# A change to a kernel

A Trainium2 kernel in Tile. Each change is traced through the code before it is run; then its result is given, and at the end why.

## The inputs

From the reference program:

~~~python
D_MODEL = 2048
BATCH = 1
SEQ = 512
DEPTH = 1
GRID_W = 64
MIX_DIM = D_MODEL
CONV_DIM = MIX_DIM // 2
NA_HEADS = 16
NA_HEAD_DIM = 64
NA_DIM = NA_HEADS * NA_HEAD_DIM
CONV_K = 31
WIN_H = 8
WIN_W = 16
IN_COLS = 2 * CONV_DIM + 3 * NA_DIM
D_FF = 5632
FFN_K = 3
EPS = 1e-6
kernel_name = "hybrid_conformer_conv_natten_convffn"
_drawn_inputs = setup_inputs
def setup_inputs(seed: int = 0) -> dict:
    key = jax.random.key(seed)
    ks = jax.random.split(key, 18)
    L = DEPTH
    def nrm(k, shape, scale):
        return jax.random.normal(k, shape, jnp.float32) * scale
    return {
        "x": nrm(ks[0], (BATCH, SEQ, D_MODEL), 1.0),
        "attn_norm_g": 1.0 + nrm(ks[1], (L, D_MODEL), 0.02),
        "w_in": nrm(ks[2], (L, D_MODEL, IN_COLS), D_MODEL ** -0.5),
        "conv_dw_w": nrm(ks[3], (L, CONV_K, CONV_DIM), CONV_K ** -0.5),
        "conv_dw_b": nrm(ks[4], (L, CONV_DIM), 0.02),
        "conv_ln_g": 1.0 + nrm(ks[5], (L, CONV_DIM), 0.02),
        "conv_ln_b": nrm(ks[6], (L, CONV_DIM), 0.02),
        "rpb": nrm(ks[7], (L, NA_HEADS, 2 * WIN_H - 1, 2 * WIN_W - 1), 0.1),
        "conv_out_g": 1.0 + nrm(ks[8], (L, CONV_DIM), 0.02),
        "na_out_g": 1.0 + nrm(ks[9], (L, NA_DIM), 0.02),
        "w_out": nrm(ks[10], (L, MIX_DIM, D_MODEL), MIX_DIM ** -0.5),
        "ffn_norm_g": 1.0 + nrm(ks[11], (L, D_MODEL), 0.02),
        "w_up": nrm(ks[12], (L, D_MODEL, 2 * D_FF), D_MODEL ** -0.5),
        "ffn_dw_w": nrm(ks[13], (L, FFN_K, 2 * D_FF), FFN_K ** -0.5),
        "ffn_dw_b": nrm(ks[14], (L, 2 * D_FF), 0.02),
        "w_down": nrm(ks[15], (L, D_FF, D_MODEL), D_FF ** -0.5),
        "final_norm_g": 1.0 + nrm(ks[16], (D_MODEL,), 0.02),
    }
def setup_inputs(seed=0):
    import zlib
    import numpy as np
    out = dict(_drawn_inputs(seed))
    spreads = {}
    factors = {'conv_dw_b': 2.711,
     'conv_ln_g': 4.234,
     'conv_ln_b': 4.912,
     'conv_out_g': 5.575,
     'na_out_g': 5.259,
     'ffn_norm_g': 5.03,
     'ffn_dw_b': 5.051,
     'final_norm_g': 2.902}
    for name, (base, spread) in spreads.items():
        noise = np.random.default_rng([zlib.crc32(name.encode()), seed]).standard_normal(out[name].shape)
        drawn = base * np.exp(spread * noise) if base else spread * noise
        out[name] = __import__('jax').numpy.asarray(drawn.astype(out[name].dtype))
    for name, factor in factors.items():
        out[name] = (out[name] * factor).astype(out[name].dtype)
    return out
~~~

## The kernel

This version passes the check below.

~~~python
from contextlib import ExitStack, contextmanager, nullcontext
import numpy as np
import concourse.bass as bass
import concourse.tile as tile
from concourse import mybir
from concourse.masks import make_identity
from concourse._compat import with_exitstack
F32 = mybir.dt.float32
F32R = mybir.dt.float32r
AF = mybir.ActivationFunctionType
ALU = mybir.AluOpType
AX = mybir.AxisListType
P = 128
D = 2048
S = 512
GW = 64
CONV = 1024
HEADS = 16
DH = 64
NA = 1024
CK = 31
WH = 8
WW = 16
FF = 5632
EPS = 1e-6
KD = D // P
NC_ = CONV // P
NP_ = HEADS // 2
NF = FF // P
U = 8
PAD = CK // 2
BLK = 16
NB = GW // BLK
HG = 8
KEYS = ((0, 0), (1, 0), (1, 1), (0, 2))
WITHIN = ((0, 1, 2, 3), (1, 0, 3, 2))
H = S // 2
NK = NF // 2
KEEP = 4
NT = 75
NR = 9
AHEAD = 3
FAR = 8
NW = 4
WARM = 11
SOONER = 100
TAPS = 4
NEG = -1.0e30
TURN = (3, 2, 4, 5, 1, 0, 6)
FIRST = (3, 2, 5, 0)
TURN2 = (3, 0, 4, 1, 2, 6, 5)
Q = D // 2 // S
TAIL = 4
ROW = 2048
ORDER = "aaaqqaqaaaqqaqqq"
NORM_AT = 5
LATER = (5, 6)
RA_AFTER = 5
PCOLS = [("g1", KD), ("dww", NC_ * CK), ("dwb", NC_), ("lng", NC_), ("lnb", NC_), ("cog", NC_),
         ("nag", NC_), ("g2", KD), ("fww", 2 * NF * 3), ("fwb", 2 * NF)]
POFF = {}
_o = 0
for _n, _w in PCOLS:
    POFF[_n] = _o
    _o += _w
NPAR = _o
@with_exitstack
def layer(ctx: ExitStack, tc: tile.TileContext, xT, xn, w_0, w_in, w_out, w_up, w_down, par, tab, g3, out):
    nc = tc.nc
    consts = ctx.enter_context(tc.tile_pool(name="consts", bufs=1))
    wpool = ctx.enter_context(tc.tile_pool(name="w", bufs=3))
    tp = ctx.enter_context(tc.tile_pool(name="t", bufs=NT))
    sm = ctx.enter_context(tc.tile_pool(name="sm", bufs=2))
    dram = ctx.enter_context(tc.tile_pool(name="dram", bufs=1, space=bass.MemoryType.DRAM))
    psm = ctx.enter_context(tc.tile_pool(name="psm", bufs=3, space=bass.MemoryType.PSUM))
    psa = ctx.enter_context(tc.tile_pool(name="psa", bufs=1, space=bass.MemoryType.PSUM))
    @contextmanager
    def shifted(by):
        at = tc.cur_priority
        tc.cur_priority = max(at + by, 0)
        yield
        tc.cur_priority = at + (tc.cur_priority - max(at + by, 0))
    def t2(name, dt=F32):
        return tp.tile([P, S], dt, tag="t2k", name=name)
    def t4(shape, name):
        return wpool.tile(shape, F32, tag="raw", name=name, bufs=NR)
    prm = consts.tile([P, NPAR], F32, name="prm")
    g1 = consts.tile([P, KD], F32, name="g1")
    nc.scalar.dma_start(g1, par[:, :KD])
    cuts = (0, 1, 2, 4, 8, 12, 16)
    first = []
    for k0, k1 in zip(cuts[:3], cuts[1:4]):
        first.append(t2("we")[:, :2 * (k1 - k0) * P])
        nc.scalar.dma_start(first[-1], w_0[:, 2 * k0 * P:2 * k1 * P])
    def pc(name, i):
        o = POFF[name] + i
        return prm[:, o:o + 1]
    ones_r = consts.tile([P, P], F32R, name="ones")
    ones = ones_r.bitcast(F32)
    nc.vector.memset(ones, 1.0)
    idle = t2("idle")
    nc.scalar.activation(idle[:, :1], ones[:, :1], AF.Sqrt)
    ps = psm.tile([P, S], F32, tag="mm", name="warm")
    for _ in range(WARM):
        nc.tensor.matmul(ps[:, :P], ones, ones, start=True, stop=True)
    ident = consts.tile([P, P], F32, name="ident")
    make_identity(nc, ident)
    def raw_unit(src, n):
        raw = t4([P, U * P], "raw")
        return raw, nc.sync.dma_start(raw[:, :n], src)
    def parts(raw, n):
        hi = wpool.tile([P, U * P], F32R, tag="whi", name="whi", bufs=NW)
        lo = wpool.tile([P, U * P], F32R, tag="wlo", name="wlo", bufs=NW)
        with tc.issue_after(copies.pop().ins) if copies else nullcontext():
            i = nc.scalar.activation(hi[:, :n], raw[:, :n], AF.Copy)
        j = nc.vector.tensor_sub(lo[:, :n], raw[:, :n], hi[:, :n].bitcast(F32))
        with tc.issue_after(j.ins), shifted(600):
            for _ in range(min(len(taps), TAPS)):
                taps.pop(0)()
        return hi, lo, i, j
    def unit(src, n):
        return parts(raw_unit(src, n)[0], n)[:2]
    tight, taps, copies = [], [], []
    def group(ps, ws, ms, first, last):
        for k, ((hi, _, wk), (mh, ml)) in enumerate(zip(ws, ms)):
            hi = hi[:, wk * P:(wk + 1) * P]
            nc.tensor.matmul(ps, hi, mh, start=first and k == 0, stop=False)
            nc.tensor.matmul(ps, hi, ml, start=False, stop=False)
        for k, ((_, lo, wk), (mh, _)) in enumerate(zip(ws, ms)):
            i = nc.tensor.matmul(ps, lo[:, wk * P:(wk + 1) * P], mh, start=False, stop=last and k == len(ws) - 1)
        return i
    steps, asteps = [], []
    def tick(behind):
        for todo in (steps, asteps):
            while todo:
                try:
                    with tc.issue_after(behind.ins):
                        next(todo[0])
                    break
                except StopIteration:
                    todo.pop(0)
    plan, made = [], []
    def weights():
        at = weights.at
        weights.at += 1
        for i in range(at, min(at + 1 + FAR, len(plan))):
            if i in sums:
                sums.pop(i)()
        while len(made) < min(at + 1 + AHEAD, len(plan)):
            made.append(plan[len(made)]())
        return made[at]
    weights.at = 0
    sums = {}
    A11, A12, A21, A22 = range(4)
    wsum = {c: [dram.tile([P, U * P], F32, name=f"ws{c}_{k}") for k in range(NK)] for c in (1, 2, 4, 6)}
    jobs = [(c, k) for c in (1, 4, 2, 6) for k in range(NK)]
    open_job = []
    def behind(i, ins):
        tc.add_manual_dep(i.ins, ins.ins.name,
                          mybir.DependencyInfo(mybir.DependencyClass.Sync, mybir.DependencyReason.DATA),
                          reason="behind")
    def sum_ahead(ins):
        job = jobs.pop(0) if jobs else None
        if job:
            c, k = job
            a = {1: w_down[k, A22], 2: w_down[k, A21], 4: wsum[1][k], 6: wsum[4][k]}[c]
            behind(nc.gpsimd.dma_start(wsum[c][k], a), ins)
        if open_job:
            c, k = open_job.pop()
            nc.gpsimd.dma_start(wsum[c][k], w_down[k, {1: A21, 2: A11, 4: A11, 6: A12}[c]], accum_op=ALU.add,
                                max_dma_last_dim=ROW)
        if job:
            open_job.append(job)
    def split(src, g, name):
        h, l = t2(name + "h", F32R), t2(name + "l", F32R)
        nc.scalar.activation(h, src, AF.Copy, scale=g)
        nc.vector.scalar_tensor_tensor(l, src, g, h.bitcast(F32), op0=ALU.mult, op1=ALU.subtract)
        return h, l
    def sum_sq(acc, src, first, to=slice(0, S)):
        if first:
            nc.scalar.activation(acc, src, AF.Square)
        else:
            q = t2("sq")[:, to]
            nc.scalar.activation(q, src, AF.Square)
            nc.vector.tensor_add(acc, acc, q)
    def stat():
        if where:
            return psa.tile([P, S], F32, tag="tr", name="st", bufs=2)
        return psa.tile([P, 2, S], F32, tag="sc", name="st")[:, 0]
    where = []
    def root_steps(sums, n, name, bank=None):
        v, r, y = (sm.tile([P, S // P], F32, tag="rs" + c, name="rs" + c) for c in "vry")
        h = sm.tile([P, S // P], F32R, tag="rsh", name="rsh")
        nc.vector.tensor_scalar(v, sums, 1.0 / n, EPS, op0=ALU.mult, op1=ALU.add)
        nc.scalar.activation(r, v, AF.Sqrt)
        nc.vector.tensor_mul(y, r, r)
        nc.vector.tensor_add(y, y, v)
        nc.vector.reciprocal(y, y)
        nc.vector.scalar_tensor_tensor(y, y, 2.0, r, op0=ALU.mult, op1=ALU.mult)
        nc.vector.tensor_copy(h, y)
        nc.vector.tensor_sub(v, y, h.bitcast(F32))
        dg = [t2("dg", F32R) for _ in range(2)]
        for d, x in zip(dg, (h.bitcast(F32), v)):
            for i in range(S // P):
                nc.vector.tensor_scalar(d[:, i * P:(i + 1) * P], ident, x[:, i:i + 1], None, op0=ALU.mult)
        yield
        ps = bank() if bank else stat()
        for i in range(2):
            nc.tensor.matmul(ps, ones_r, dg[i], start=i == 0, stop=i == 1)
        res = t2(name)
        nc.scalar.activation(res, ps, AF.Copy)
        return res
    def rsqrt_steps(acc, n, name, bank=None):
        ps = stat()
        for i in range(S // P):
            nc.tensor.matmul(ps[:, i:i + 1], acc[:, i * P:(i + 1) * P], ones[:, 0:1], start=True, stop=True)
        return (yield from root_steps(ps[:, :S // P], n, name, bank))
    xs, x1 = [], []
    pin = tc.keep_in_program_order
    def split_x(k, x):
        h, l = t2("xh", F32R), t2("xl", F32R)
        pin(nc.scalar.activation(h, x, AF.Copy, scale=g1[:, k:k + 1]))
        pin(nc.vector.scalar_tensor_tensor(l, x, g1[:, k:k + 1], h.bitcast(F32), op0=ALU.mult, op1=ALU.subtract))
        xs.append((h, l))
    def piece(raw, k0, k1):
        if k1 - k0 > 2:
            raw, i = raw_unit(w_0[:, 2 * k0 * P:2 * k1 * P], 2 * (k1 - k0) * P)
            pin(i)
            w = parts(raw, 2 * (k1 - k0) * P)
        else:
            w = t2("weh", F32R)[:, :2 * (k1 - k0) * P], t2("wel", F32R)[:, :2 * (k1 - k0) * P]
            w += nc.scalar.activation(w[0], raw, AF.Copy), nc.vector.tensor_sub(w[1], raw, w[0].bitcast(F32))
        pin(w[2])
        pin(w[3])
        return k0, k1, w[0], w[1]
    pieces, early = [], []
    for k in range(2):
        x = t2("x")
        pin(nc.sync.dma_start(x, xT[0][:, k * S:(k + 1) * S]))
        split_x(k, x)
        pieces.append(piece(first[k], k, k + 1))
    for p, at in ((1, 2), (2, 3), (3, 0), (4, 4), (5, 0), (6, 5), (7, 0)):
        x = t4([P, 2 * S], "x")
        pin(nc.sync.dma_start(x, xT[p]))
        for k in range(2):
            split_x(2 * p + k, x[:, k * S:(k + 1) * S])
        if at:
            pieces.append(piece(first[2] if at == 2 else None, cuts[at], cuts[at + 1]))
    squares = sm.tile([P, S // P, 2], F32, tag="ss", name="ss")
    for u in range(2):
        raw, i = raw_unit(w_in[NC_ + 1, :, u * U * P:(u + 1) * U * P], U * P)
        pin(i)
        for t in range(2 * u, 2 * u + 2):
            for i in range(2):
                x = t4([P, D // 2], "xn")
                pin(nc.sync.dma_start(x, xn[t * P:(t + 1) * P, i * D // 2:(i + 1) * D // 2]))
                if t == 2 * u and i == 0:
                    w = parts(raw, U * P)
                    pin(w[2])
                    pin(w[3])
                    early.append(w[:2])
                pin(nc.scalar.activation(x, x, AF.Square, accum_out=squares[:, t, i:i + 1]))
    last = pin(nc.sync.dma_start(prm, par))
    for i in range(6):
        plan.append(lambda i=i: early[i - 4] if i > 3 else None)
    a_, q_ = iter(range(NC_)), iter(range(NP_))
    for step in ORDER:
        i = next(a_ if step == "a" else q_)
        for n in ((NC_ + i, i) if step == "a" else (2 * NC_ + j * NP_ + i for j in range(3))):
            for u in range(KD // U):
                plan.append(lambda n=n, u=u: unit(w_in[n, :, u * U * P:(u + 1) * U * P], U * P))
    del plan[6:12]
    for half in range(2):
        for d in range(KD):
            plan.append(lambda half=half, d=d: unit(w_out[half, d], U * P))
    rstd, late = [], []
    def stats1():
        for _ in range(3):
            yield
        sums = sm.tile([P, S // P], F32, tag="s1", name="s1")
        nc.vector.tensor_reduce(sums, squares, axis=AX.X, op=ALU.add)
        rstd.append((yield from root_steps(sums, D, "rstd1")))
    steps.append(stats1())
    def project(n):
        ps = psm.tile([P, S], F32, tag="mm", name="pj")
        for u in range(KD // U):
            w = weights()
            m = group(ps, [(*w, k) for k in range(U)], xs[u * U:(u + 1) * U], u == 0, u == KD // U - 1)
            tick(m)
            if weights.at > 6 and weights.at % 2:
                sum_ahead(m)
            while late:
                late.pop()()
        return ps
    ys, ypair = [], []
    def glu(i):
        pg, pv = project(NC_ + i), project(i)
        late.append(lambda: gated(i, pg, pv))
    def first_glu():
        two = [psa.tile([P, S], F32, tag="tr", name="pj", bufs=2) for _ in range(2)]
        for n, (k0, k1, hi, lo) in enumerate(pieces):
            if n > 1:
                weights()
            for k in range(k0, k1):
                for x in range(2):
                    for i, ps in enumerate(two):
                        o = (2 * (k - k0) + i) * P
                        nc.tensor.matmul(ps, hi[:, o:o + P], xs[k][x], start=k == x == 0, stop=False)
            for k in range(k0, k1):
                for i, ps in enumerate(two):
                    o = (2 * (k - k0) + i) * P
                    m = nc.tensor.matmul(ps, lo[:, o:o + P], xs[k][0], start=False, stop=k == KD - 1)
            if n > 1:
                tick(m)
        late.append(lambda: gated(0, *two))
    def gated(i, pg, pv):
        g = t2("gate")
        nc.vector.tensor_mul(g, pg, rstd[0])
        nc.scalar.activation(g, g, AF.Sigmoid)
        nc.vector.tensor_mul(g, g, rstd[0])
        h = t2("ch")
        nc.vector.tensor_mul(h, pv, g)
        if i % 2 == 0:
            ypair.append(t4([P, 2, S], "y"))
        y = ypair[-1][:, i % 2]
        def tap(j):
            o = POFF["dww"] + i * CK + j
            a, b = max(PAD - j, 0), S + min(PAD - j, 0)
            if j == PAD:
                nc.vector.tensor_scalar(y, h, prm[:, o:o + 1], pc("dwb", i), op0=ALU.mult, op1=ALU.add)
            else:
                nc.vector.scalar_tensor_tensor(y[:, a:b], h[:, a + j - PAD:b + j - PAD], prm[:, o:o + 1], y[:, a:b],
                                               op0=ALU.mult, op1=ALU.add)
        taps.extend(lambda j=j: tap(j) for j in [PAD] + [j for j in range(CK) if j != PAD])
        ys.append(y)
    ma, ra = [], []
    def group_a():
        yield
        while taps:
            yield
        acc = t2("acc")
        nc.vector.tensor_add(acc, ys[0], ys[1])
        for i in range(2, NC_):
            nc.vector.tensor_add(acc, acc, ys[i])
        yield
        ps = psa.tile([P, 2, S], F32, tag="sc", name="st")[:, 0]
        nc.tensor.matmul(ps, ones, acc, start=True, stop=True)
        mu = t2("mu")
        nc.vector.tensor_scalar(mu, ps, 1.0 / CONV, None, op0=ALU.mult)
        acc = t2("acc")
        for i in range(NC_):
            nc.vector.tensor_sub(ys[i], ys[i], mu)
            sum_sq(acc, ys[i], i == 0)
        yield
        yield
        r = yield from rsqrt_steps(acc, CONV, "rln")
        acc = t2("acc")
        for i in range(NC_):
            nc.vector.tensor_mul(ys[i], ys[i], r)
            nc.scalar.activation(ys[i], ys[i], AF.Silu, scale=pc("lng", i), bias=pc("lnb", i))
            ma.append(split(ys[i], pc("cog", i), "ma"))
        for i in range(NC_):
            sum_sq(acc, ys[i], i == 0)
        for _ in range(RA_AFTER):
            yield
        ra.append((yield from rsqrt_steps(acc, CONV, "ra",
                                          lambda: psa.tile([P, S], F32, tag="po", name="st"))))
    mb, rb = [], []
    acc_na = t2("accna")
    def grid(t, c0, w):
        return t.rearrange("p (r c) -> p r c", c=GW)[:, :, c0:c0 + w]
    def qkv(p):
        got = []
        for j, nm in enumerate("qkv"):
            ps = project(2 * NC_ + j * NP_ + p)
            if nm == "q":
                t = t2(nm)
                by = "p (r b c) -> p r b c"
                nc.vector.tensor_mul(t.rearrange("p (b r c) -> p r b c", b=NB, r=WH),
                                     ps.rearrange(by, b=NB, r=WH), rstd[0].rearrange(by, b=NB, r=WH))
            else:
                t = t2(nm)
                by = "p (r g c) -> p r g c"
                nc.vector.tensor_mul(t.rearrange("p (g r c) -> p r g c", g=2 * NB, r=WH),
                                     ps.rearrange(by, g=2 * NB, r=WH), rstd[0].rearrange(by, g=2 * NB, r=WH))
            if nm == "k":
                ks = t2("ks")
                at = "p (n s k) -> p n s k"
                for i, by in enumerate((slice(1, NB), slice(0, NB - 1))):
                    nc.scalar.activation(ks.rearrange(at, s=2, k=DH)[:, :NB - 1, i], t.rearrange(at, s=2, k=DH)[:, by, i],
                                         AF.Copy)
                t = t, ks
            got.append(t)
        return got
    def attend(p, q, ks, v):
        hps = [slice(j * DH, (j + 1) * DH) for j in range(2)]
        vt, soft = [], []
        def turned_v():
            ps = psa.tile([P, NB, P], F32, tag="po", name="trv")
            for c in range(NB):
                m = nc.tensor.transpose(ps[:, c, :], v[:, c * P:(c + 1) * P], ident)
                if c:
                    pin(m)
            vt.extend(t2("vt").rearrange("p (c k) -> p c k", c=NB) for _ in range(2))
            nc.scalar.activation(vt[0], ps, AF.Copy)
            for hp, by in zip(hps, (slice(1, NB), slice(0, NB - 1))):
                nc.scalar.activation(vt[1][hp, :NB - 1], ps[hp, by], AF.Copy)
        def scores(b0, both, more=False):
            for i in range(2):
                b = b0 + i
                for j, hp in enumerate(hps):
                    m = nc.tensor.matmul(both[j][:, i, :], q[hp, b * P:(b + 1) * P],
                                         ks[KEYS[b][0]][hp, KEYS[b][1] * P:][:, :2 * P],
                                         start=True, stop=True)
                    if more or i or j:
                        pin(m)
        def softmax(both):
            two = tabs.pop(0)
            for j in range(2):
                tb = two[:, j]
                s = t2("s").rearrange("p (i k) -> p i k", i=2)
                nc.vector.scalar_tensor_tensor(s, both[j], DH ** -0.5, tb, op0=ALU.mult, op1=ALU.add)
                nm = sm.tile([P, 2], F32, tag="nm", name="nm")
                nc.vector.tensor_reduce(nm, s, axis=AX.X, op=ALU.max, negate=True)
                su = sm.tile([P, 2], F32, tag="su", name="su")
                for i in range(2):
                    nc.scalar.activation(s[:, i], s[:, i], AF.Exp, bias=nm[:, i:i + 1], accum_out=su[:, i:i + 1])
                nc.vector.reciprocal(su, su)
                for i in range(2):
                    nc.scalar.activation(s[:, i], s[:, i], AF.Copy, scale=su[:, i:i + 1])
                soft.append(s)
        pts = []
        def turn(two, more=False):
            for j in range(2):
                s, ps = soft.pop(0), two[j]
                for i in range(2):
                    for ch in range(2):
                        m = nc.tensor.transpose(ps[:, 2 * i + ch, :], s[:, i, ch * P:(ch + 1) * P], ident)
                        if more or i or j or ch:
                            pin(m)
        def turned_p(two):
            for ps in two:
                pt = t2("pt").rearrange("p (c k) -> p c k", c=4)
                with shifted(-SOONER):
                    i = nc.scalar.activation(pt, ps, AF.Copy)
                pts.append(pt)
            copies[:] = [i]
        def values(po, b0, more=False):
            for i in range(2):
                b = b0 + i
                for ch in range(2):
                    for j in (1, 0):
                        hp = hps[j]
                        m = nc.tensor.matmul(grid(po, b * BLK, BLK)[hp], vt[KEYS[b][0]][:, KEYS[b][1] + ch, hp],
                                             pts[b0 + j][:, 2 * i + ch, :], start=(ch == 0), stop=(ch == 1))
                        if more or (i, ch, j) != (0, 0, 1):
                            pin(m)
        tabs = []
        def table(b0):
            tb = t4([P, 2, 2, 2 * P], "tab")
            i = nc.sync.dma_start(tb, tab[2 * p:2 * p + 2, :, b0 // 2:b0 // 2 + 2].rearrange("h p k c -> p h k c"))
            if p == 0:
                pin(i)
            tabs.append(tb)
        table(0)
        table(2)
        yield
        both = psa.tile([P, 2, 2, 2 * P], F32, tag="sc", name="sc")
        both = [both[:, j] for j in range(2)]
        more = [psa.tile([P, 2, 2 * P], F32, tag="tr", name="sc", bufs=2) for _ in range(2)]
        turned_v()
        scores(0, both, True)
        scores(2, more, True)
        softmax(both)
        softmax(more)
        for _ in range(4 if p in LATER else 3):
            yield
        both = psa.tile([P, 2, 4, P], F32, tag="sc", name="trp")
        both = [both[:, j] for j in range(2)]
        more = [psa.tile([P, 4, P], F32, tag="tr", name="trp", bufs=2) for _ in range(2)]
        turn(both)
        turn(more, True)
        turned_p(both + more)
        yield
        po = psa.tile([P, S], F32, tag="po", name="po")
        values(po, 0)
        values(po, 2, True)
        ao = t2("ao")
        nc.scalar.activation(ao, po, AF.Copy)
        mb.append(split(ao, pc("nag", p), "mb"))
        sum_sq(acc_na, ao, p == 0)
        yield
    p, n = -1, 0
    for step in ORDER:
        if step == "a":
            if n < 2:
                with tc.issue_after(last.ins):
                    glu(n) if n else first_glu()
            else:
                glu(n)
            n += 1
            continue
        p += 1
        steps.append(attend(p, *qkv(p)))
        if p == NORM_AT:
            asteps.append(group_a())
    x2 = []
    for d in range(KD):
        xk = t2("x2")
        nc.sync.dma_start(xk, xT[d // 2][:, d % 2 * S:(d % 2 + 1) * S])
        x2.append(xk)
    def out_half(m, read):
        for d in range(KD):
            w = weights()
            ps = psm.tile([P, S], F32, tag="mm", name="po2")
            i = group(ps, [(*w, k) for k in range(U)], m, True, True)
            tick(i)
            if d % 3 == 0:
                sum_ahead(i)
            read(d, ps)
    wait = []
    def norm_b():
        rb.append((yield from rsqrt_steps(acc_na, NA, "rna")))
    def read_a(d, ps):
        wait.append((d, ps))
        while ra and wait:
            d, ps = wait.pop(0)
            t = t2("oa")
            nc.vector.tensor_mul(t, ps, ra[0])
            nc.vector.tensor_add(x2[d], x2[d], t)
    steps.append(norm_b())
    assert len(ma) == NC_
    out_half(ma, read_a)
    assert not steps and not asteps and not wait
    acc2 = t2("acc2")
    xt = dram.tile([S // P, P, D], F32, name="xt")
    comb = [[] for _ in range(7)]
    def halves(src, c):
        t = t2("xc", F32R)
        nc.scalar.activation(t[:, :H], src, AF.Copy)
        nc.vector.tensor_sub(t[:, H:], src, t[:, :H].bitcast(F32))
        comb[c].append(t)
    def turned(d):
        ps = psa.tile([P, S // P, P], F32, tag="tr", name="trx", bufs=2)
        for t in range(S // P):
            nc.tensor.transpose(ps[:, t, :], x2[d][:, t * P:(t + 1) * P], ident)
        r = t2("xt").rearrange("p (t k) -> p t k", t=S // P)
        nc.scalar.activation(r, ps, AF.Copy, scale=1.0 if d < KD // 2 else -1.0)
        nc.scalar.dma_start(xt[:, :, d * P:(d + 1) * P].rearrange("t p k -> p t k"), r)
    def after(d, ps):
        t = t2("oa")
        nc.vector.tensor_mul(t, ps, rb[0])
        nc.vector.tensor_add(x2[d], x2[d], t)
        t = t2("b")
        nc.scalar.activation(t, x2[d], AF.Copy, scale=pc("g2", d))
        bs[d % 2] = t[:, :H], t[:, H:]
        if d % 2 == 0:
            return
        (b11, b12), (b21, b22) = bs
        t, u = t2("t"), t2("t")
        t1, t2_, t3, t4_ = t[:, :H], t[:, H:], u[:, :H], u[:, H:]
        halves(b11, 3)
        nc.vector.tensor_sub(t3, b22, b12)
        halves(t3, 2)
        nc.vector.tensor_sub(t1, b11, b12)
        nc.vector.scalar_tensor_tensor(t2_, b22, -1.0, t1, op0=ALU.mult, op1=ALU.subtract)
        halves(t2_, 4)
        halves(b21, 5)
        halves(t1, 1)
        nc.vector.scalar_tensor_tensor(t4_, t2_, -1.0, b21, op0=ALU.mult, op1=ALU.subtract)
        halves(t4_, 0)
        halves(b22, 6)
        for i in (d - 1, d):
            sum_sq(acc2, x2[i], i == 0)
        for i in (d - 2, d - 1):
            if i >= 0:
                turned(i)
    bs = [None, None]
    rstd2 = []
    fwn = consts.tile([P, 3 * NF], F32, name="fwn")
    nc.vector.tensor_scalar(fwn, prm[:, POFF["fww"] + 3 * NF:POFF["fww"] + 6 * NF], -1.0, None, op0=ALU.mult)
    def stats2():
        rstd2.append((yield from rsqrt_steps(acc2, D, "rstd2")))
        turned(KD - 1)
    def factors(f, at):
        def load(q):
            a["q", q] = raw_unit(w_up[f, q], U * P)[0]
            return a["q", q]
        def summed(c, q1, q2):
            a[c] = raw_unit(w_up[f, q1], U * P)[0]
            nc.gpsimd.dma_start(a[c], w_up[f, q2], accum_op=ALU.add)
        def make(c):
            if c in plain and ("q", plain[c]) not in a:
                load(plain[c])
            if c in plain:
                return a["q", plain[c]]
            if c == 1:
                return a[1]
            if c == 4:
                add(a[2], a[2], load(A22))
            elif c == 6:
                add(a[2], a[2], a["q", A12])
            return a[2]
        a = {}
        plain = {0: A22, 3: A11, 5: A12}
        sums[at + TURN.index(2)] = lambda: summed(2, A21, A11)
        sums[at + TURN.index(1)] = lambda: summed(1, A22, A21)
        return [lambda c=c: parts(make(c), U * P)[:2] for c in TURN]
    add = nc.vector.tensor_add
    for f in range(NF):
        plan.extend(factors(f, len(plan)))
    order2 = [*range(NK - KEEP // 2, NK), *range(NK - KEEP // 2)]
    def unit2(c, k):
        return unit(wsum[c][k] if c in wsum else w_down[k, {0: A22, 3: A11, 5: A12}[c]], U * P)
    for c in TURN2:
        for k in order2:
            plan.append(lambda c=c, k=k: (unit2(c, k), pre.pop(0) if pre else operand(c, k)))
    out_half(mb, after)
    where.append(1)
    steps.append(stats2())
    pa = psa.tile([P, 2, S], F32, tag="sc", name="pu")[:, 0]
    pe = psa.tile([P, S], F32, tag="po", name="pu")
    pd_, pb, pc_ = (psm.tile([P, S], F32, tag="mm", name="pu") for _ in range(3))
    for x in (pe, pd_, pb):
        nc.tensor.matmul(x, comb[3][0][:, :P], comb[3][0], start=True, stop=True)
    def up(f, done):
        def product(c, ps, more):
            hi, lo = wt = weights()
            turns = [(part, n, k) for part, n in ((lo, H), (hi, S))[::-1 if c in FIRST else 1]
                     for k in range(U)]
            if f == 0 and c == 3:
                turns.sort(key=lambda a: a[2])
            for j, (part, n, k) in enumerate(turns):
                i = nc.tensor.matmul(ps[:, :n], part[:, k * P:(k + 1) * P], comb[c][k][:, :n],
                                     start=j == 0 and not more, stop=j == 2 * U - 1, skip_group_check=more)
                if j == 0 and tight:
                    pin(i)
            tick(i)
            done(TURN.index(c), i)
        def copied(to, ps):
            with shifted(-100):
                nc.scalar.activation(to, ps, AF.Copy)
        def folded(to, ps):
            nc.scalar.activation(to, ps[..., H:], AF.Copy)
            add(to, to, ps[..., :H])
        product(3, pa, False)
        tight[:] = [1] * (f > 0)
        copied(pd_, pa)
        product(2, pc_, False)
        w = t2("w")[:, :H]
        folded(w, pc_)
        product(4, pa, True)
        copied(pe, pa)
        product(5, pd_, True)
        g = t2("g")
        folded(g[:, :H], pd_)
        product(1, pa, True)
        copied(pb, pa)
        product(0, pe, True)
        v = t2("vl")
        by = v.rearrange("p (i t) -> p i t", i=2)
        folded(by[:, 1], pa)
        folded(by[:, 0], pe)
        add(by, by, w.unsqueeze(1).broadcast_to([P, 2, H]))
        product(6, pb, True)
        folded(g[:, H:], pb)
        return g, v
    def conv3(a, n):
        y = t2("uy")
        o = POFF["fww"] + 3 * n
        w, o = (prm, o) if n < NF else (fwn, o - POFF["fww"] - 3 * NF)
        nc.scalar.activation(y, a, AF.Identity, scale=w[:, o + 1:o + 2], bias=pc("fwb", n))
        nc.vector.scalar_tensor_tensor(y[:, 1:], a[:, :S - 1], w[:, o:o + 1], y[:, 1:], op0=ALU.mult, op1=ALU.add)
        nc.vector.scalar_tensor_tensor(y[:, :S - 1], a[:, 1:], w[:, o + 2:o + 3], y[:, :S - 1],
                                       op0=ALU.mult, op1=ALU.add)
        return y
    hs = [None] * NF
    hd = [dram.tile([P, S], F32, name=f"h{f}") for f in range(NF - KEEP)]
    def hidden(f, done):
        g, v = up(f, done)
        def finish():
            nc.vector.tensor_mul(g, g, rstd2[0])
            a = conv3(g, f)
            yield
            nc.vector.tensor_mul(v, v, rstd2[0])
            b = conv3(v, NF + f)
            yield
            nc.scalar.activation(a, a, AF.Silu)
            nc.vector.tensor_mul(a, a, b)
            if f < NF - KEEP:
                nc.sync.dma_start(hd[f], a)
            else:
                hs[f] = a
        if f == NF - 1:
            steps.append(finish())
        else:
            for _ in finish():
                pass
    def operand(c, k):
        if c in (3, 5, 6):
            src = hs[2 * k + (c != 3)][:, H if c == 6 else 0:][:, :H]
        else:
            (b11, b12), (b21, b22) = ((hs[i][:, :H], hs[i][:, H:]) for i in (2 * k, 2 * k + 1))
            t = t2("hc")
            src, m = t[:, :H], t[:, H:]
            if c == 2:
                nc.vector.tensor_sub(src, b22, b12)
            elif c == 1:
                nc.vector.tensor_sub(src, b11, b12)
            else:
                nc.vector.tensor_sub(m, b11, b12)
                nc.vector.scalar_tensor_tensor(src, b22, -1.0, m, op0=ALU.mult, op1=ALU.subtract)
                if c == 0:
                    nc.vector.scalar_tensor_tensor(src, src, -1.0, b21, op0=ALU.mult, op1=ALU.subtract)
        t = t2("ho", F32R)
        nc.scalar.activation(t[:, :H], src, AF.Copy)
        nc.vector.tensor_sub(t[:, H:], src, t[:, :H].bitcast(F32))
        return t
    back = [f for p in range(2) for f in range(p, NF - KEEP, 2)]
    pre = []
    def again(at, i):
        if at in (1, 3):
            pre.extend(operand(TURN2[0], k) for k in order2[len(pre):KEEP // 2 + (at > 1)])
        for _ in range(6):
            if back:
                f = back.pop(0)
                hs[f] = t2("h")
                behind(nc.gpsimd.dma_start(hs[f], hd[f]), i)
    def paced(at, i):
        if at == 3:
            sum_ahead(i)
    for f in range(NF):
        hidden(f, again if f == NF - 1 else paced)
    assert not jobs and not open_job and not back
    tight.clear()
    def four(first):
        if first:
            b = psa.tile([P, 2, S], F32, tag="sc", name="pd2")
            return [b[:, 0], b[:, 1]] + [psa.tile([P, S], F32, tag="tr", name="pd", bufs=2) for _ in range(2)]
        return [psm.tile([P, S], F32, tag="mm", name="pd") for _ in range(3)] + [psa.tile([P, S], F32, tag="po",
                                                                                         name="pd")]
    def product2(c, ps, more):
        def feed(got, banks, start, stop):
            for kind in range(3):
                for i in banks:
                    t, d = divmod(i, Q)
                    d = slice(d * S, (d + 1) * S)
                    for j, ((wh, wl), h) in enumerate(got):
                        o = H if kind == 1 else 0
                        w = wl if kind == 2 else wh
                        m = nc.tensor.matmul(ps[i], h[:, o + t * P:o + (t + 1) * P], w[:, d],
                                             start=start and not more and kind == 0 and j == 0,
                                             stop=stop and kind == 2 and j == len(got) - 1, skip_group_check=more)
            return m
        n = NK - TAIL if c == TURN2[-1] else NK
        for j in range(n):
            tick(feed([weights()], range(2 * Q), j == 0, j == NK - 1))
        if n < NK:
            got = [weights() for _ in range(NK - n)]
            assert not steps
            for i in range(2 * Q):
                feed(got, [i], False, True)
                yield i
    def rest(th, dh):
        r = []
        for i in range(2 * Q):
            t, d = divmod(i, Q)
            x = t2("xr")
            o = (Q * dh + d) * S
            nc.sync.dma_start(x, xt[2 * th + t][:, o:o + S])
            r.append(x)
        return r
    gs = []
    def factors3():
        for d in range(2 * Q):
            gs.append(t2("g3"))
            nc.sync.dma_start(gs[d], g3[:, d * S:(d + 1) * S])
            yield
        for g in gs[Q:]:
            nc.vector.tensor_scalar(g, g, -1.0, None, op0=ALU.mult)
            yield
    sq = [sm.tile([P, 2, 2 * Q], F32, tag="sq", name="sq") for _ in range(2)]
    def taken(x, ps):
        for a, b in zip(x, ps):
            add(a, a, b)
            yield
    def ready(x, ps, th, dh, only=range(2 * Q), fused=()):
        for i in only:
            t, d = divmod(i, Q)
            o = d + Q * (1 - dh)
            d += Q * dh
            add(x[i], x[i], ps[i])
            q = t2("sq")
            nc.scalar.activation(q, x[i], AF.Square, accum_out=sq[th][:, t, o:o + 1])
            if i not in fused:
                nc.vector.tensor_mul(x[i], x[i], gs[d])
            yield
    def all_but_one(th, t):
        m = sm.tile([P, 1], F32, tag="nm", name="rsm")
        nc.vector.tensor_reduce(m, sq[th][:, t, :2 * Q - 1], axis=AX.X, op=ALU.add)
        nc.vector.tensor_scalar(m, m, 1.0 / D, EPS, op0=ALU.mult, op1=ALU.add)
        return m
    def write(th, t, ys, most=None, fused=()):
        most = most or all_but_one(th, t)
        v, r, y = (sm.tile([P, 1], F32, tag="rs" + c, name="rs" + c) for c in "vry")
        last = sq[th][:, t, 2 * Q - 1:]
        nc.scalar.activation(r, last, AF.Sqrt, scale=1.0 / D, bias=most)
        nc.vector.tensor_scalar(v, last, 1.0 / D, most, op0=ALU.mult, op1=ALU.add)
        nc.vector.scalar_tensor_tensor(v, r, r, v, op0=ALU.mult, op1=ALU.add)
        nc.vector.reciprocal(v, v)
        nc.vector.tensor_scalar(y, v, r, 2.0, op0=ALU.mult, op1=ALU.mult)
        for d in reversed(range(Q)):
            for dh in range(2):
                i = t * Q + d
                x = ys[dh][i]
                if dh:
                    nc.scalar.activation(x, x, AF.Copy, scale=y)
                elif i in fused:
                    nc.vector.scalar_tensor_tensor(x, x, y, gs[d], op0=ALU.mult, op1=ALU.mult)
                else:
                    nc.vector.tensor_scalar(x, x, y, None, op0=ALU.mult)
                o = (Q * dh + d) * S
                (nc.scalar if dh else nc.sync).dma_start(out[(2 * th + t) * P:(2 * th + t + 1) * P, o:o + S], x)
                yield
    def run(c, ps, more):
        for _ in product2(c, ps, more):
            pass
    def then(*g):
        for x in g:
            yield from x
    a = four(True)
    run(3, a, False)
    e3 = rest(0, 0)
    steps.append(taken(e3, a))
    b = four(False)
    run(0, b, False)
    e0 = rest(0, 1)
    steps += [taken(e0, b), factors3()]
    run(4, a, True)
    e4 = rest(1, 0)
    steps.append(taken(e4, a))
    b = four(False)
    run(1, b, False)
    e1 = rest(1, 1)
    steps.append(taken(e1, b))
    run(2, a, True)
    steps += [ready(e0, a, 0, 1), ready(e1, a, 1, 1)]
    run(6, b, True)
    steps += [ready(e4, b, 1, 0), write(1, 0, (e4, e1)), write(1, 1, (e4, e1))]
    a = four(True)
    fused = [i for i in range(2 * Q) if i % Q == Q - 1]
    for i in product2(5, a, False):
        with shifted(-100):
            for _ in ready(e3, a, 0, 0, (i,), fused):
                pass
            if i % Q == Q - 2:
                most = all_but_one(0, i // Q)
        if i % Q == Q - 1:
            for _ in write(0, i // Q, (e3, e0), most, fused):
                pass
def _cols(a):
    return np.asarray(a).reshape(-1, P).T
def _units(w):
    k, n = w.shape
    return w.reshape(k // P, P, n // P, P).transpose(2, 1, 0, 3).reshape(n // P, P, k)
def kernel(**inputs):
    import concourse.bacc as bacc
    from concourse.bass_utils import run_bass_kernel_spmd
    a = {n: np.asarray(v) for n, v in inputs.items()}
    xT = np.ascontiguousarray(a["x"][0].T.reshape(KD // 2, 2, P, S).transpose(0, 2, 1, 3)).reshape(KD // 2, P, 2 * S)
    w_in = np.ascontiguousarray(_units(a["w_in"][0]))
    w_0 = np.ascontiguousarray(np.stack([w_in[NC_].reshape(P, KD, P), w_in[0].reshape(P, KD, P)], 2)).reshape(P, -1)
    wo = a["w_out"][0]
    w_out = np.stack([_units(wo[:CONV]), _units(wo[CONV:])])
    w_up = _units(a["w_up"][0])
    w_down = np.ascontiguousarray(a["w_down"][0].reshape(NK, 2, P, 2, U * P).transpose(0, 3, 1, 2, 4)
                                  .reshape(NK, 4, P, U * P))
    wu = w_up.reshape(2, NF, P, KD // 2, 2, P).transpose(1, 0, 4, 2, 3, 5).reshape(NF, 4, P, U * P)
    w_up = np.ascontiguousarray(wu)
    par = np.concatenate([
        _cols(a["attn_norm_g"][0]),
        a["conv_dw_w"][0].T.reshape(NC_, P, CK).transpose(1, 0, 2).reshape(P, -1),
        _cols(a["conv_dw_b"][0]), _cols(a["conv_ln_g"][0]), _cols(a["conv_ln_b"][0]),
        _cols(a["conv_out_g"][0]), _cols(a["na_out_g"][0]), _cols(a["ffn_norm_g"][0]),
        a["ffn_dw_w"][0].T.reshape(2 * NF, P, 3).transpose(1, 0, 2).reshape(P, -1),
        _cols(a["ffn_dw_b"][0])], axis=1)
    g3 = np.ascontiguousarray(np.broadcast_to(a["final_norm_g"], (P, D)))
    rpb = a["rpb"][0]
    qr, qc = np.divmod(np.arange(P), BLK)
    kg, kr, kc = np.unravel_index(np.arange(2 * P), (NB, WH, HG))
    tab = np.full((HEADS, 3, P, 2 * P), NEG, rpb.dtype)
    for kind, b in ((0, 0), (1, 1), (2, 3)):
        c = b * BLK + qc[:, None]
        swapped, at = KEYS[b]
        k = ((2 * at + swapped + np.array(WITHIN[swapped])[kg]) * HG + kc)[None, :]
        start = np.clip(c - WW // 2, 0, GW - WW)
        q_, k_ = np.nonzero((k >= start) & (k < start + WW))
        tab[:, kind, q_, k_] = rpb[:, kr[k_] - qr[q_] + WH - 1, (k - c)[q_, k_] + WW - 1]
    tab = np.ascontiguousarray(tab.transpose(0, 2, 1, 3))
    arrays = {"xT": xT, "xn": np.ascontiguousarray(a["x"][0]), "w_0": w_0, "w_in": w_in,
              "w_out": w_out, "w_up": w_up, "w_down": w_down,
              "par": np.ascontiguousarray(par), "tab": tab, "g3": g3}
    nc = bacc.Bacc("TRN2", target_bir_lowering=False, num_devices=1, dynamic_dma_scratch_size=1024)
    args = [nc.dram_tensor(f"in_{n}", v.shape, mybir.dt.from_np(v.dtype), kind="ExternalInput").ap()
            for n, v in arrays.items()]
    out = nc.dram_tensor("out_T", (S, D), F32, kind="ExternalOutput").ap()
    with tile.TileContext(nc) as tc:
        layer(tc, *args, out)
    r = run_bass_kernel_spmd(nc, [{f"in_{n}": v for n, v in arrays.items()}], core_ids=[0])
    return np.asarray(r.results[0]["out_T"])[None]
~~~

## The check

Each version is built for the chip and then run in the instruction-level simulator with its race detector on. The run must end, and the outputs must be finite and agree with the reference within bounds. A version can fail by a data race, a semaphore race, a deadlock, NaN or inf, wrong values, a read of memory that it has not written, or a refusal by the build. The simulator fills memory that was never written with NaN and refuses most reads of bytes that still belong to an earlier tile. Tile gives a tile its slot at its first write; tiles of one tag take their slots in the order in which the code first writes them, while other ready work may be reordered; a deadlock over slots is found when the kernel is built.

## Change 1, to the kernel above

~~~diff
--- before.py
+++ after.py
@@ -32,8 +32,11 @@
 BLK = 16
 NB = GW // BLK
 HG = 8
-KEYS = ((0, 0), (1, 0), (1, 1), (0, 2))
-WITHIN = ((0, 1, 2, 3), (1, 0, 3, 2))
+EDGE, MID = (0, 3), (1, 2)
+KEYS = ((0, 0, 3 * DH), (1, 0, 4 * DH), (1, 2 * DH, 4 * DH), (0, 5 * DH, 3 * DH))
+ALL, LOW, HIGH = slice(0, P), slice(0, DH), slice(DH, P)
+ATEDGE = ((0, ALL), (1, LOW)), ((1, HIGH), (2, ALL))
+ATMID = ((0, ALL), (1, ALL)), ((2, ALL), (3, ALL))
 H = S // 2
 NK = NF // 2
 KEEP = 4
@@ -405,21 +408,19 @@
             nc.scalar.activation(vt[0], ps, AF.Copy)
             for hp, by in zip(hps, (slice(1, NB), slice(0, NB - 1))):
                 nc.scalar.activation(vt[1][hp, :NB - 1], ps[hp, by], AF.Copy)
-        def scores(b0, both, more=False):
-            for i in range(2):
-                b = b0 + i
+        def scores(pair, both, more=False):
+            for i, b in enumerate(pair):
+                swapped, at, w = KEYS[b]
                 for j, hp in enumerate(hps):
-                    m = nc.tensor.matmul(both[j][:, i, :], q[hp, b * P:(b + 1) * P],
-                                         ks[KEYS[b][0]][hp, KEYS[b][1] * P:][:, :2 * P],
+                    m = nc.tensor.matmul(both[j][:, i, :], q[hp, b * P:(b + 1) * P], ks[swapped][hp, at:at + w],
                                          start=True, stop=True)
                     if more or i or j:
                         pin(m)
-        def softmax(both):
-            two = tabs.pop(0)
+        def softmax(both, w, tb):
             for j in range(2):
-                tb = two[:, j]
-                s = t2("s").rearrange("p (i k) -> p i k", i=2)
-                nc.vector.scalar_tensor_tensor(s, both[j], DH ** -0.5, tb, op0=ALU.mult, op1=ALU.add)
+                flat = t2("s")[:, :2 * w]
+                s = flat.rearrange("p (i k) -> p i k", i=2)
+                nc.vector.scalar_tensor_tensor(s, both[j], DH ** -0.5, tb(j), op0=ALU.mult, op1=ALU.add)
                 nm = sm.tile([P, 2], F32, tag="nm", name="nm")
                 nc.vector.tensor_reduce(nm, s, axis=AX.X, op=ALU.max, negate=True)
                 su = sm.tile([P, 2], F32, tag="su", name="su")
@@ -428,63 +429,60 @@
                 nc.vector.reciprocal(su, su)
                 for i in range(2):
                     nc.scalar.activation(s[:, i], s[:, i], AF.Copy, scale=su[:, i:i + 1])
-                soft.append(s)
+                soft.append(flat)
         pts = []
         def turn(two, more=False):
             for j in range(2):
                 s, ps = soft.pop(0), two[j]
-                for i in range(2):
-                    for ch in range(2):
-                        m = nc.tensor.transpose(ps[:, 2 * i + ch, :], s[:, i, ch * P:(ch + 1) * P], ident)
-                        if more or i or j or ch:
-                            pin(m)
+                for c in range(ps.shape[1]):
+                    m = nc.tensor.transpose(ps[:, c, :], s[:, c * P:(c + 1) * P], ident)
+                    if more or c or j:
+                        pin(m)
         def turned_p(two):
             for ps in two:
-                pt = t2("pt").rearrange("p (c k) -> p c k", c=4)
+                pt = t2("pt")[:, :ps.shape[1] * P].rearrange("p (c k) -> p c k", k=P)
                 with shifted(-SOONER):
                     i = nc.scalar.activation(pt, ps, AF.Copy)
                 pts.append(pt)
             copies[:] = [i]
-        def values(po, b0, more=False):
-            for i in range(2):
-                b = b0 + i
-                for ch in range(2):
+        def values(po, pair, pt, places, more=False):
+            for i, b in enumerate(pair):
+                for n, (c, rows) in enumerate(places[i]):
+                    swapped, at, w = KEYS[b]
+                    g = (at + c * P - i * w) // P if rows != HIGH else at // P
                     for j in (1, 0):
                         hp = hps[j]
-                        m = nc.tensor.matmul(grid(po, b * BLK, BLK)[hp], vt[KEYS[b][0]][:, KEYS[b][1] + ch, hp],
-                                             pts[b0 + j][:, 2 * i + ch, :], start=(ch == 0), stop=(ch == 1))
-                        if more or (i, ch, j) != (0, 0, 1):
+                        m = nc.tensor.matmul(grid(po, b * BLK, BLK)[hp], vt[swapped][rows, g, hp],
+                                             pt[j][rows, c, :], start=n == 0, stop=n == 1)
+                        if more or (i, n, j) != (0, 0, 1):
                             pin(m)
-        tabs = []
-        def table(b0):
-            tb = t4([P, 2, 2, 2 * P], "tab")
-            i = nc.sync.dma_start(tb, tab[2 * p:2 * p + 2, :, b0 // 2:b0 // 2 + 2].rearrange("h p k c -> p h k c"))
+        we, wm = KEYS[0][2], KEYS[1][2]
+        te, tm = t4([P, 2, 2 * we], "tab"), t4([P, 2, wm], "tab")
+        for tb, at in ((te, slice(0, 2 * we)), (tm, slice(2 * we, None))):
+            i = nc.sync.dma_start(tb, tab[2 * p:2 * p + 2, :, at].rearrange("h p k -> p h k"))
             if p == 0:
                 pin(i)
-            tabs.append(tb)
-        table(0)
-        table(2)
         yield
-        both = psa.tile([P, 2, 2, 2 * P], F32, tag="sc", name="sc")
-        both = [both[:, j] for j in range(2)]
-        more = [psa.tile([P, 2, 2 * P], F32, tag="tr", name="sc", bufs=2) for _ in range(2)]
+        both = psa.tile([P, 2, S], F32, tag="sc", name="sc")
+        both = [both[:, j, :2 * we].rearrange("p (i k) -> p i k", i=2) for j in range(2)]
+        more = [psa.tile([P, 2, wm], F32, tag="tr", name="sc", bufs=2) for _ in range(2)]
         turned_v()
-        scores(0, both, True)
-        scores(2, more, True)
-        softmax(both)
-        softmax(more)
+        scores(EDGE, both, True)
+        scores(MID, more, True)
+        softmax(both, we, lambda j: te[:, j].rearrange("p (i k) -> p i k", i=2))
+        softmax(more, wm, lambda j: tm[:, j].unsqueeze(1).broadcast_to([P, 2, wm]))
         for _ in range(4 if p in LATER else 3):
             yield
         both = psa.tile([P, 2, 4, P], F32, tag="sc", name="trp")
-        both = [both[:, j] for j in range(2)]
+        both = [both[:, j, :3] for j in range(2)]
         more = [psa.tile([P, 4, P], F32, tag="tr", name="trp", bufs=2) for _ in range(2)]
         turn(both)
         turn(more, True)
         turned_p(both + more)
         yield
         po = psa.tile([P, S], F32, tag="po", name="po")
-        values(po, 0)
-        values(po, 2, True)
+        values(po, EDGE, pts[:2], ATEDGE)
+        values(po, MID, pts[2:], ATMID, True)
         ao = t2("ao")
         nc.scalar.activation(ao, po, AF.Copy)
         mb.append(split(ao, pc("nag", p), "mb"))
@@ -887,16 +885,19 @@
     g3 = np.ascontiguousarray(np.broadcast_to(a["final_norm_g"], (P, D)))
     rpb = a["rpb"][0]
     qr, qc = np.divmod(np.arange(P), BLK)
-    kg, kr, kc = np.unravel_index(np.arange(2 * P), (NB, WH, HG))
-    tab = np.full((HEADS, 3, P, 2 * P), NEG, rpb.dtype)
-    for kind, b in ((0, 0), (1, 1), (2, 3)):
+    tab = np.full((HEADS, P, 2 * KEYS[0][2] + KEYS[1][2]), NEG, rpb.dtype)
+    o = 0
+    for b in (0, 3, 1):
         c = b * BLK + qc[:, None]
-        swapped, at = KEYS[b]
-        k = ((2 * at + swapped + np.array(WITHIN[swapped])[kg]) * HG + kc)[None, :]
+        swapped, at, w = KEYS[b]
+        g = np.arange(at, at + w) // DH
+        g = g + 1 + np.where(g % 2, -1, 1) if swapped else g
+        kr, kc = np.divmod(np.arange(w) % DH, HG)
+        k = (g * HG + kc)[None, :]
         start = np.clip(c - WW // 2, 0, GW - WW)
         q_, k_ = np.nonzero((k >= start) & (k < start + WW))
-        tab[:, kind, q_, k_] = rpb[:, kr[k_] - qr[q_] + WH - 1, (k - c)[q_, k_] + WW - 1]
-    tab = np.ascontiguousarray(tab.transpose(0, 2, 1, 3))
+        tab[:, q_, o + k_] = rpb[:, kr[k_] - qr[q_] + WH - 1, (k - c)[q_, k_] + WW - 1]
+        o += w
     arrays = {"xT": xT, "xn": np.ascontiguousarray(a["x"][0]), "w_0": w_0, "w_in": w_in,
               "w_out": w_out, "w_up": w_up, "w_down": w_down,
               "par": np.ascontiguousarray(par), "tab": tab, "g3": g3}
~~~

### Trace

1. The diff, hunk by hunk.
- Constants: `KEYS` becomes (swapped, at, w) in key columns; `ATEDGE`, `ATMID` list (chunk, rows); `WITHIN` goes.
- `scores`, `softmax`: pairs are EDGE (0,3) with w=192 and MID (1,2) with w=256; reads `ks`, writes "sc" and "tr".
- `turn`, `turned_p`: chunk count comes from `ps.shape[1]`; tag "t2k".
- `values`: new `g`, partition slices `rows` of `vt` and `pt`, writes "po".
- Tables: `te` [P,2,384] and `tm` [P,2,256] on tag "raw".
- PSUM views: "sc" as [P,2,S] cut to 384, "trp" cut to 3 chunks.
- Host: `tab` is [16,128,640], blocks 0, 3, 1.

2. Are the key windows right and written? `t` holds 8 groups of 64 keys, group g being grid columns 8g..8g+7.
- `ks` in (n,s): s=0 takes t[n+1,0], group 2n+2; s=1 takes t[n,1], group 2n+1, for n<3. Positions 0..5 hold groups 2,1,4,3,6,5; columns 0..383 are written.
- b=0: t[0:192], groups 0,1,2. Queries 0..15, start 0..7, keys up to 22. Covered.
- b=3: t[320:512], groups 5,6,7, columns 40..63. Start is 40..48. Covered.
- b=1: ks[0:256], groups 2,1,4,3, columns 8..39. Start 8..23, last key 38.
- b=2: ks[128:384], groups 4,3,6,5, columns 24..55; the read ends at the last written column.

3. Does the host table match? For b=1: g=0..3 gives 0+1+1=2, 1+1-1=1, 4, 3, the order in `ks`. b=0 gives 0,1,2 at o=0; b=3 gives 5,6,7 at o=192; b=1 sits at o=384; total 640. Block 2 is block 1 shifted by 16 columns in both queries and keys with no clipping (start 24..39), so one table broadcast over i serves both. `te[:, j]` as (i k) puts block 0 at i=0 and block 3 at i=1, the order of EDGE. `w % DH` groups give kr, kc as in the layout (g r c). The table agrees.

4. Tables in SBUF. `te` is 3072 bytes and `tm` 2048 bytes a partition, under the 4096 of a "raw" slot; two tiles per head pair as before, both written whole by their DMA. Slot demand is unchanged. `tm[:, j].unsqueeze(1).broadcast_to` is an SBUF second input of `scalar_tensor_tensor` with one PSUM input, a step-0 read on a free dim; legal.

5. Score banks. `both[j]` is 384 fp32 at byte 2048·j, so head j has its own bank; i=1 covers columns 192..383, inside the bank. The heads are row tiles 0 and 64, and they write different banks in "sc" and different tiles in "tr". Every matmul has start and stop, so nothing accumulates. `softmax` reads only the 384 written columns and writes `flat` [:, :384] whole.

6. Transposes. EDGE: `ps.shape[1]`=3, c=0,1,2 read flat 0..383. Chunk 0 is block 0 keys 0..127; chunk 1 has block 0 keys 128..191 on partitions 0..63 and block 3 keys 0..63 on partitions 64..127; chunk 2 is block 3 keys 64..191. `turned_p` copies exactly 3 chunks. MID has 4 chunks as before. `pts` is [edge h0, edge h1, mid h0, mid h1], matching `pts[:2]` and `pts[2:]`.

7. Indices in `values`.
- b=0, n=0: c=0, ALL, g=0: groups 0,1.
- b=0, n=1: c=1, LOW, g=128//128=1: vt[0][0:64,1] is group 2.
- b=3, n=0: c=1, HIGH, g=320//128=2: vt[0][64:128,2] is group 5.
- b=3, n=1: c=2, g=(320+256-192)//128=3: groups 6,7.
- b=1: g=0,1 of vt[1]: (2,1), (4,3). b=2: c=2 gives (128+256-256)//128=1, c=3 gives 2: (4,3), (6,5). vt[1] chunk 3, never written, is not read.
Both operands start on the same partition in every case. The arithmetic is right.

8. Written-bits in "po". Head j writes partitions hps[j], separate quadrants, so `start=n == 0` of one head leaves the other's bits alone. In a quadrant pair the groups run b=0 (n=0,1), b=3, b=1, b=2, each closed before the next start. This needs issue order, which `pin` asks for; the Trainium skill, "TensorE: Matmul & The Clock Gate", states that matmuls start and end in program order. Cleared bits leave finished data in place. All 64 grid columns are written before `nc.scalar.activation(ao, po, AF.Copy)`.

9. Row tiles into the one "po" bank. Before the change every `values` matmul contracted over all 128 partitions. Now the order on TensorE is:
- (b=0,n=0) j=1, j=0: rows 0..127;
- (b=0,n=1) j=1, j=0: rows LOW, K=64, row tile 0;
- (b=3,n=0) j=1, j=0: rows HIGH, K=64, row tile 64;
- (b=3,n=1): rows 0..127.
`po` is [P,512] fp32, one bank. The LOW matmul with j=0 writes partitions 0..63, and two instructions later the HIGH matmul with j=0 writes partitions 0..63 of the same bank; the LOW j=1 and HIGH j=1 pair does the same on 64..127. Can they be in flight together? Matmuls on distinct row groups run concurrently, starting a few ns apart. The Trainium skill, "PSUM — Partial Sum Buffer", states that different row tiles may not access one bank at the same time, that software must synchronise them, and that such writes into one bank and quadrant were measured to raise the collision error, at disjoint columns too.

10. Does any line separate them? `pin` fixes program order only. Tile gives two TensorE instructions queue order and no semaphore, which is not enough across row tiles. The two writes touch different columns (grid 0..15 and 48..63), and no data dependency puts a wait between them. Inputs `vt` and `pts` are all ready before `values` starts, apart from a wait on pt[0], which falls before (b=0,n=0,j=0). No wait and no drain stands between the LOW and HIGH pairs, and the pins add none. Nothing closes it: a bank conflict in "po" for every head pair, from p=0.

11. Remaining places. The removed `table` and `tabs` carried no waits, and the `p == 0` pins remain. Tile counts on "t2k", "sc", "tr" and "po" and the yields are unchanged, so no new slot cycle arises. Partial-partition operands at 0 and 64 with K=64 are legal tile positions.

12. Weighing. Windows, table, indices and written ranges all agree, so wrong values, NaN and unwritten reads are not expected. The one fault found is the LOW and HIGH row-tile matmuls writing the same bank and quadrants back to back with only queue order between them, fixed by the pinned order on every schedule. Whether the builder itself rejects this pattern is not in the printed lines. The forecast is a PSUM bank conflict reported in the first `values(po, EDGE, ...)`.

Verdict before the run: it fails with a data race (chance of passing: 30 in 100).

### Result

The version failed with a data race.

~~~text
PsumBankConflict: PSUM bank conflict (core 0): PE WRITE(po_1306) and the earlier PE WRITE(po_1306) both use PSUM bank 7, partitions 64-95, and nothing orders them: the earlier instruction is PE instruction #618 and engine PE is only synchronized with PE instructions through #583. PSUM collision: two Tensor Engine matmuls from different row tiles (stationary operands at SBUF partitions 0 and 64, tiling mode 64x64) write the same PSUM bank quadrant (partitions 64-127 and 64-127) without ordering. The PE array runs different row tiles of one tiling mode concurrently; on trn2 this is NRT error 1004 (PSUM_COLLISION) at 4 or more fp32 columns per matmul and silently wrong sums at 1-2 columns.
Prior Instruction I-1309 :  PE Matmult out=[dt.float32@po_1306_set+32768:[[512, 64], [64, 8], [1, 16]]] in=[dt.float32@pt_1264_set+128:[[512, 64], [1, 128]], dt.float32@vt_1079_set+192:[[512, 64], [1, 64]]] start_tensor_calc=False stop_tensor_calc=True tile_size=(64, 64) tile_position=(0, 64) 
Current Instruction I-1311 :  PE Matmult out=[dt.float32@po_1306_set+32816:[[512, 64], [64, 8], [1, 16]]] in=[dt.float32@pt_1264_set+32896:[[512, 64], [1, 128]], dt.float32@vt_1079_set+33088:[[512, 64], [1, 64]]] start_tensor_calc=True stop_tensor_calc=False tile_size=(64, 64) tile_position=(64, 64) 
~~~

## Trying a fix

Step 9 found it: `LOW` and `HIGH` matmuls share "po". The message gives stationary partitions 0 and 64, mode 64x64, I-1309 and I-1311, both in bank 7, partitions 64-127. Zero-padding chunk 1 into separate full-height chunks of `pt` removes both row tiles without extra slots.

~~~diff
--- before.py
+++ after.py
@@ -35,7 +35,7 @@
 EDGE, MID = (0, 3), (1, 2)
 KEYS = ((0, 0, 3 * DH), (1, 0, 4 * DH), (1, 2 * DH, 4 * DH), (0, 5 * DH, 3 * DH))
-ALL, LOW, HIGH = slice(0, P), slice(0, DH), slice(DH, P)
-ATEDGE = ((0, ALL), (1, LOW)), ((1, HIGH), (2, ALL))
-ATMID = ((0, ALL), (1, ALL)), ((2, ALL), (3, ALL))
+LOW, HIGH = slice(0, DH), slice(DH, P)
+ATEDGE = ((0, 0), (1, 1)), ((3, 2), (2, 3))
+ATMID = ((0, 0), (1, 1)), ((2, 1), (3, 2))
 H = S // 2
 NK = NF // 2
@@ -441,18 +441,20 @@
         def turned_p(two):
             for ps in two:
-                pt = t2("pt")[:, :ps.shape[1] * P].rearrange("p (c k) -> p c k", k=P)
+                pt = t2("pt").rearrange("p (c k) -> p c k", k=P)
                 with shifted(-SOONER):
-                    i = nc.scalar.activation(pt, ps, AF.Copy)
+                    i = nc.scalar.activation(pt[:, :ps.shape[1]], ps, AF.Copy)
+                    if ps.shape[1] == 3:
+                        nc.scalar.activation(pt[HIGH, 3], ps[HIGH, 1], AF.Copy)
+                        nc.vector.memset(pt[HIGH, 1], 0.0)
+                        nc.vector.memset(pt[LOW, 3], 0.0)
                 pts.append(pt)
             copies[:] = [i]
         def values(po, pair, pt, places, more=False):
             for i, b in enumerate(pair):
-                for n, (c, rows) in enumerate(places[i]):
-                    swapped, at, w = KEYS[b]
-                    g = (at + c * P - i * w) // P if rows != HIGH else at // P
+                for n, (c, g) in enumerate(places[i]):
                     for j in (1, 0):
                         hp = hps[j]
-                        m = nc.tensor.matmul(grid(po, b * BLK, BLK)[hp], vt[swapped][rows, g, hp],
-                                             pt[j][rows, c, :], start=n == 0, stop=n == 1)
+                        m = nc.tensor.matmul(grid(po, b * BLK, BLK)[hp], vt[KEYS[b][0]][:, g, hp],
+                                             pt[j][:, c, :], start=n == 0, stop=n == 1)
                         if more or (i, n, j) != (0, 0, 1):
                             pin(m)
~~~

Every `values` matmul contracts over 128 partitions, so "po" has no competing row tiles. Edge `pt` gains a fourth chunk inside its existing 512 columns; zeros cancel `vt` groups 3 and 4, which are written and finite. Tile and slot counts stay. The new risk is the copy and memset order, on which Tile places dependencies; a fault hidden later in the kernel also remains possible. Chance of passing: 88 in 100.

The patched version passed the check.

The run confirms that the conflict is gone and that values, slots and ordering pass; the patched version was not run on a chip. The patch cures the fault: zeros replace the narrow operands, and every `values` matmul reads all 128 partitions again. It gives up the 64-row contraction and adds one copy and two memsets per edge `pt`, while the 192-key windows stay. `scores` needs no mending: its two row tiles write different banks.

## Why change 1 failed

The message and the Trainium skill, "PSUM — Partial Sum Buffer", give the rule: matmuls from different row tiles of one tiling mode may not write one bank quadrant without synchronisation. Before the change every `values` matmul read all 128 partitions, one row tile, so queue order was enough.

A chip would be harmed too (not run): these matmuls write 128 fp32 columns, above the 4 at which both sources give error 1004.

The trace in hindsight. The forecast was right; steps 9 and 10 decided it.

Step 3 holds a false remark: "`w % DH` groups give kr, kc". The code is `np.divmod(np.arange(w) % DH, HG)`; `w % DH` is 0 for 192 and 256. The conclusion on the table stands.

Step 9 goes too far with "at disjoint columns too": the measurement it cites for disjoint columns is of two different engines. That row tiles conflict at disjoint columns is shown by the message.

Step 10 misplaces a wait. `for j in (1, 0)` reads `pts[1]` first, and `turned_p` writes `pts[1]` after `pts[0]` on the same engine, so a wait on `pts[1]` already covers `pt[0]`; either way it falls before the LOW pair, and the conclusion stands.

The doubt in step 12 about a builder refusal is settled: the kernel built and ran to the conflict. The patched version keeps `KEYS` and the host table, which supports steps 2 and 3 in the simulator. No second fault showed.

To carry over. When a change narrows matmul operands to partition slices that start at different multiples of 32, list the PSUM bank and quadrants each matmul writes. Two row tiles of one tiling mode in one bank quadrant need more than queue order, even at disjoint columns.
